# A change to a kernel

A Trainium2 kernel in raw Bass. Each change is traced through the code before it is run; then its result is given, and at the end why.

## The inputs

From the reference program:

~~~python
D_MODEL = 4096
BATCH = 1
SEQ = 256
DEPTH = 1
HEAD_DIM = 128
W_A = D_MODEL // 4
W_B = D_MODEL // 2
W_C = D_MODEL - W_A - W_B
D_MIX = W_A + W_B + W_C
H_A = W_A // HEAD_DIM
DQK_A = HEAD_DIM // 2
DV_A = HEAD_DIM
GATE_CAP = 15.0
H_B = W_B // HEAD_DIM
HKV_B = 4
Q_LORA = 896
IDX_H = 16
IDX_D = 64
TOPK = 256
QBLK = 128
H_C = W_C // HEAD_DIM
DK_C = HEAD_DIM
DV_C = HEAD_DIM
CONV_K = 4
CHUNK = 64
EPS = 1e-6
IN_SPLITS = (H_A * DQK_A, H_A * DQK_A, W_A, H_A, H_A, W_A, W_A,
             Q_LORA, HKV_B * HEAD_DIM, HKV_B * HEAD_DIM, IDX_D, IDX_H, W_B,
             3 * W_C, H_C, H_C, W_C)
N_IN = sum(IN_SPLITS)
kernel_name = "hymba_style_mlstm_dsa_gdn_hybrid"
_drawn_inputs = setup_inputs
def setup_inputs(seed: int = 0) -> dict:
    key = jax.random.key(seed)
    ks = jax.random.split(key, 18)
    f32 = jnp.float32
    L = DEPTH
    def nrm(k, shape, scale):
        return scale * jax.random.normal(k, shape, f32)
    x = jax.random.normal(ks[0], (BATCH, SEQ, D_MODEL), f32)
    norm_g = 1.0 + nrm(ks[1], (L, D_MODEL), 0.02)
    w_in = nrm(ks[2], (L, D_MODEL, N_IN), D_MODEL ** -0.5)
    w_out = nrm(ks[3], (L, D_MIX, D_MODEL), D_MIX ** -0.5)
    m_ib = nrm(ks[4], (L, H_A), 0.1)
    m_fb = 3.0 + nrm(ks[5], (L, H_A), 0.5)
    m_norm_g = 1.0 + nrm(ks[6], (L, W_A), 0.02)
    a_cq_g = 1.0 + nrm(ks[7], (L, Q_LORA), 0.02)
    a_wuq = nrm(ks[8], (L, Q_LORA, W_B), Q_LORA ** -0.5)
    a_wuqi = nrm(ks[9], (L, Q_LORA, IDX_H * IDX_D), Q_LORA ** -0.5)
    a_qn_g = 1.0 + nrm(ks[10], (L, HEAD_DIM), 0.02)
    a_kn_g = 1.0 + nrm(ks[11], (L, HEAD_DIM), 0.02)
    a_ki_g = 1.0 + nrm(ks[12], (L, IDX_D), 0.02)
    a_ki_b = nrm(ks[13], (L, IDX_D), 0.02)
    d_conv_w = nrm(ks[14], (L, CONV_K, 3 * W_C), CONV_K ** -0.5)
    d_a_log = jnp.log(jax.random.uniform(ks[15], (L, H_C), f32, 1.0, 16.0))
    dt = jnp.exp(jax.random.uniform(ks[16], (L, H_C), f32, math.log(1e-3), math.log(1e-1)))
    d_dt_bias = dt + jnp.log(-jnp.expm1(-dt))
    d_norm_g = 1.0 + nrm(ks[17], (L, DV_C), 0.02)
    return {"x": x, "norm_g": norm_g, "w_in": w_in, "w_out": w_out,
            "m_ib": m_ib, "m_fb": m_fb, "m_norm_g": m_norm_g,
            "a_cq_g": a_cq_g, "a_wuq": a_wuq, "a_wuqi": a_wuqi, "a_qn_g": a_qn_g,
            "a_kn_g": a_kn_g, "a_ki_g": a_ki_g, "a_ki_b": a_ki_b,
            "d_conv_w": d_conv_w, "d_a_log": d_a_log, "d_dt_bias": d_dt_bias, "d_norm_g": d_norm_g}
def setup_inputs(seed=0):
    import zlib
    import numpy as np
    out = dict(_drawn_inputs(seed))
    spreads = {}
    factors = {'norm_g': 3.459,
     'm_ib': 8.0,
     'm_norm_g': 8.0,
     'a_cq_g': 7.461,
     'a_qn_g': 8.0,
     'a_kn_g': 8.0,
     'a_ki_g': 7.654,
     'a_ki_b': 8.0,
     'd_norm_g': 8.0}
    for name, (base, spread) in spreads.items():
        noise = np.random.default_rng([zlib.crc32(name.encode()), seed]).standard_normal(out[name].shape)
        drawn = base * np.exp(spread * noise) if base else spread * noise
        out[name] = jnp.asarray(drawn.astype(out[name].dtype))
    for name, factor in factors.items():
        out[name] = (out[name] * factor).astype(out[name].dtype)
    return out
~~~

## The kernel

This version passes the check below. Parts that the changes do not touch are left out, as marked.

~~~python
from contextlib import ExitStack
import concourse.bass as bass
from concourse import mybir
F32 = mybir.dt.float32
F32R = mybir.dt.float32r
BF16 = mybir.dt.bfloat16
ALU = mybir.AluOpType
ACT = mybir.ActivationFunctionType
AX_X = mybir.AxisListType.X
P = 128
D = 4096
SEQ = 256
M = SEQ // P
KT = D // P
HEAD = 128
W_A, W_B, W_C = D // 4, D // 2, D // 4
H_A, H_B, H_C = W_A // HEAD, W_B // HEAD, W_C // HEAD
# ... lines 18 to 24 left out
TOPK = min(256, SEQ // 4)
CONV_K = 4
# ... lines 27 to 44 left out
G_AI, G_AF, G_CB, G_CA, G_KI, G_WI, G_W = 0, 8, 16, 24, 32, 96, 112
R_NORM, R_CQ, R_QN, R_KN, R_KIG, R_KIB, R_MN, R_DN, R_N = 0, 32, 39, 40, 41, 42, 43, 51, 52
N_TAP = CONV_K * 3 * W_C // P
CH = 3 * W_C // P
RAW_BUFS = 4
# ... lines 50 to 55 left out
NEWTON = 3
BLK = 32
NB = P // BLK
# ... lines 59 to 67 stand in the diff
    def block(kind, arg, operand, kts, per, width, matrix, col):
        blocks.append(dict(kind=kind, arg=arg, operand=operand, kts=kts, per=per, width=width, matrix=matrix,
                           col=col))
# ... lines 71 to 73 left out
    for j in range(6):
        project("conv", j, C_CQKV + 512 * j)
    project("gates", 512, C_BCQ + 512, Q_LORA - 512 + G_W)
# ... lines 77 to 102 left out
    woven = [[] for _ in chunks]
    def end(kind, arg=0):
        return next(last[b] for b, x in enumerate(blocks) if x["kind"] == kind and x["arg"] == arg)
    def weave(at, pieces, every=1):
        for piece in pieces:
            woven[at] += [] if piece is None else piece if isinstance(piece, list) else [piece]
            at += every
        return at
    for b, x in enumerate(blocks):
        woven[last[b]].append(("evac", b))
    woven[NX - 1].append(("par", 0))
    for j in range(6):
# ... lines 115 to 121 stand in the diff
        at = weave(at, [("ca", u), None, ("cg", u), None])
    at = weave(at + 5, [("cl", i) for i in range(len(LANE_STEPS))])
    at += 7
    for u in range(len(UNITS)):
        for lv in MERGES:
            at = weave(at, [("ct", (u, lv)), ("cm", (u, lv)), ("cu", (u, lv))])
    for u, (hg, m) in enumerate(UNITS):
        at = weave(at, [("cv", u), ("ck", u) if m == 0 else ("cs", u), ("cr", u), ("co", u), ("cy", u), None])
    at = max(at, end("bkv", 512) + 1)
    at = weave(at, [("bn", 0), None, None, ("bkn", 0), None, None] + [("bt", i) for i in range(4)] + [("bkt", 0)])
    assert at <= end("silu", W_A + 512 * 3) + 1, (at, end("silu", W_A + 512 * 3))
    at = weave(end("bi", 0) + 1, [("bit", 0)] + [("bsc", (0, p)) for p in range(4)])
    at = weave(max(at, end("bi", 1) + 1), [("bit", 1)] + [("bsc", (1, p)) for p in range(4)])
    for m in range(M):
        at = weave(at, [("btk", (m, i)) for i in range(0, TOPK // 8, 3 - m)] + [("bts", (m, 0)), ("bts", (m, 1))])
    assert at <= end("bq", 0) + 1, (at, end("bq", 0))
    for g in range(HKV):
        at = weave(end("bq", g) + 1, [("bqn", g), None, None, ("bqt", g)])
        for v in range(3):
            at = weave(at, [("bs", (g, v)), None, ("bp", (g, v)), ("bo", (g, v))])
# ... lines 142 to 146 left out
    at = end("av", 1) + 2
    for h in range(H_A):
        at = weave(at, [("ae", h), None, None, ("ap", h), None, None, ("ay", h), None])
    at = weave(at + 1, [("yt", i) for i in range(4)], 2)
    assert at <= end("out1", 7), (at, end("out1", 7))
    use, order = 0, {}
# ... lines 153 to 158 left out
def hybrid_kernel(nc, x, norm_g, w_in, w_out, m_ib, m_fb, m_norm_g, a_cq_g, a_wuq, a_wuqi, a_qn_g, a_kn_g,
                  a_ki_g, a_ki_b, d_conv_w, d_a_log, d_dt_bias, d_norm_g, out):
    blocks, chunks, last, woven, _ = plan()
# ... lines 162 to 170 left out
    with ExitStack() as ctx:
        def sb(name, shape, dt=F32, stack=ctx):
            return stack.enter_context(nc.sbuf_tensor(name, shape, dt))
        def sem(name):
            return ctx.enter_context(nc.semaphore(name))
        def region(names):
            with ExitStack() as stack:
                return [sb(n, s, d, stack) for n, s, d in names]
        acc = [[ctx.enter_context(nc.psum_tensor(f"acc{b}{m}", [P, 512], F32)) for m in range(M)] for b in range(2)]
        mix = [ctx.enter_context(nc.psum_tensor(f"mix{b}", [P, 512], F32)) for b in range(4)]
        op_hi = sb("op_hi", [P, KT, SEQ], F32R)
        op_lo = sb("op_lo", [P, KT, SEQ], F32R)
        w_raw = sb("w_raw", [P, RAW_BUFS, 1024])
        w_hi = sb("w_hi", [P, SPLIT_BUFS, 1024], F32R)
        w_lo = sb("w_lo", [P, SPLIT_BUFS, 1024], F32R)
        _, csq_hi, _, csq_lo = region([("y_0", [P, W_A + 1024], F32), ("csq_hi", [P, 2, 512], F32R),
                                       ("y_1", [P, D - 1024], F32), ("csq_lo", [P, 2, 512], F32R)])
        y = sb("y", [P, M, D])
# ... lines 189 to 202 stand in the diff
        hcol = sb("hcol", [8, 8])
        eps = sb("eps", [P, 1])
        ssq = sb("ssq", [P, M, NX // M])
        rstd = sb("rstd", [P, M])
        newton = sb("newton", [P, 8])
        newton2 = ssq[:, 0, :]
        newton_act = sb("newton_act", [P, 1])
        st = sb("st", [P, 48])
        kiT = sb("kiT", [P, SEQ])
        xs, norm_in = region([("xs", [P, M, D], F32), ("norm_in", [P, P], F32)])
        _, par_in, tap_in = region([("xs_", [P, M, D + P], F32), ("par_in", [P, P], F32), ("tap_in", [P, P], F32)])
        cT, c_kb, c_gam, c_vk, c_bt = region(
            [("cT", [P, CH, SEQ], F32), ("c_kb", [P, 4, P], F32), ("c_gam", [P, 4, P], F32),
# ... lines 216 to 221 stand in the diff
        lanes = len(UNITS) * 4 * NB
        lane_a = c_vk[0:lanes].rearrange("p i a c -> p (i a c)").rearrange("p (r c) -> p r c", r=BLK)
        lane_u = kv[0:lanes, 0, :].rearrange("p (r c) -> p r c", r=BLK)
        lane_t = c_gam[0:lanes].rearrange("p a c -> p (a c)")
        lane_in_dram = nc.dram_tensor("lane_in_dram", (M, 2 * 4, NB, BLK, BLK), F32)
        lane_out_dram = nc.dram_tensor("lane_out_dram", (M, 2 * 4, NB, BLK, BLK), F32)
        def lane_blocks(col, m, k):
            rows_k = slice(k * BLK, k * BLK + BLK)
            return y[rows_k, m, col:col + 1024].rearrange("r (s c) -> r s c", c=P)[:, :, rows_k]
        kdup = kv[:, 1, 512:512 + SEQ].rearrange("p (m d) -> p m d", m=M)
        cq_hi, cq_lo, qs, b_sq, b_qT, b_kT, sc, b_s, b_p, b_pT, top8 = region(
            [("cq_hi", [P, QKT, SEQ], F32R), ("cq_lo", [P, QKT, SEQ], F32R), ("qs", [P, M, 512], F32),
# ... lines 234 to 241 stand in the diff
        norm_in_ready = sem("norm_in_ready")
        x_ready = [sem(f"x_ready{q}") for q in range(len(X_PARTS))]
# ... lines 244 to 259 left out
        az_ready = sem("az_ready")
        g_act = sem("g_act")
# ... lines 262 to 269 stand in the diff
        c_sq = sem("c_sq")
        c_sq_lo = sem("c_sq_lo")
        c_r = sem("c_r")
        c_nd = sem("c_nd")
# ... lines 274 to 286 left out
        b_score = sem("b_score")
        bq_norm = sem("bq_norm")
# ... lines 289 to 294 stand in the diff
        y_hi_ready = sem("y_hi_ready")
        x_again = [sem(f"x_again{n}") for n in range(D // 512)]
# ... lines 297 to 301 left out
        def raw_dmas(c):
# ... lines 303 to 305 left out
            dst = w_raw[:, c % RAW_BUFS, 0:n * blk["width"]].rearrange("p (k n) -> p k n", k=n)
            src = matrix[blk["matrix"]][:, k0:k0 + n, :]
            if blk["kind"] == "gates":
                g0 = blk["width"] - G_W
                return [(dst[:, :, g:g + w], src[:, :, col:col + w]) for g, col, w in
# ... lines 311 to 319 left out
        def bank(use):
            return mix[use % 4]
        def wait_filled(eng, use):
            eng.wait_ge(filled[use % 4], use // 4 + 1)
        def wait_emptied(eng, use):
            if use >= 4:
                eng.wait_ge(emptied[use % 4], use // 4)
# ... lines 327 to 330 left out
        use_of = {(name, arg): U0 + use for slot in woven for name, arg, use in slot}
        def wait_read(eng, name, arg, i=0):
            use = use_of[name, arg] + i
            eng.wait_ge(emptied[use % 4], use // 4 + 1)
# ... lines 335 to 351 left out
        def _(sp):
# ... lines 353 to 355 left out
            def weights(c):
                if c >= RAW_BUFS:
                    sp.wait_ge(lo_ready, c - RAW_BUFS + 1)
                for dst, src in raw_dmas(c):
                    sp.dma_start(dst, src).then_inc(raw_ready[c % RAW_BUFS], 16)
# ... lines 361 to 387 left out
        def _(pool):
            steps = [0]
            def step(ins):
                steps[0] += 1
                ins.then_inc(pool_step, 1)
                pool.wait_ge(pool_step, steps[0])
            def select(view, op, fill, base, pattern, cm):
                step(nc.gpsimd.affine_select(out=view, in_=view, compare_op=op, fill=fill, base=base,
                                             pattern=pattern, channel_multiplier=cm))
            step(nc.gpsimd.memset(ident[:], 0.0))
            select(ident[:], ALU.not_equal, 1.0, 0, [[-1, P]], 1)
# ... lines 399 to 406 stand in the diff
            select(cap[:], ALU.is_ge, -BIG, 0, [[-1, P]], 1)
            step(nc.gpsimd.memset(low[:], 0.0))
            select(low[:], ALU.is_ge, NEG, 0, [[-1, P]], 1)
            step(nc.gpsimd.memset(level[:], 0.0))
            for i, lv in enumerate(MERGES):
# ... lines 412 to 415 left out
                select(v, ALU.is_ge, 0.0, -b, [[-2 * b, n], [0, b]], 1)
                select(v, ALU.is_ge, 0.0, 2 * b - 1, [[2 * b, n], [0, b]], -1)
            nc.gpsimd.engine_nop().then_inc(const_ready, 1)
            pool.wait_ge(c_sq_lo, 8)
            step(nc.gpsimd.memset(lane_u, 0.0))
            step(nc.gpsimd.memset(lane_u.rearrange("p r c -> p (r c)")[:, 0:BLK * BLK:BLK + 1], 1.0))
# ... lines 422 to 428 stand in the diff
                                   lane_blocks(W_A, m, k)).then_inc(lane_stored, 16)
            pool.wait_ge(lane_stored, 16 * M * NB)
# ... lines 431 to 436 left out
            for m in range(M):
                for k in range(NB):
# ... lines 439 to 444 stand in the diff
                        wait_read(pool, "yt", i)
                pool.dma_start(out_acc(n), x_dram[:, :, 512 * n:512 * n + 512]).then_inc(x_again[n], 16)
# ... lines 447 to 451 left out
        def _(pe):
            def end_fill(ins, use):
                ins.then_inc(filled[use % 4], 1)
            def turn(dst, src, n=P):
                return nc.tensor.transpose(dst, src, ident[0:n, 0:n])
            def chunk(c):
# ... lines 458 to 463 left out
                hi, lo = {"h": (op_hi, op_lo), "cq": (cq_hi, cq_lo), "y": (op_hi, op_lo)}[blk["operand"]]
# ... lines 465 to 470 left out
                for i, kt, ms in order:
# ... lines 472 to 476 left out
                    if blk["kind"] in ("out1", "out2") and blk["arg"] == 0:
                        wait_read(pe, "yt", kt // 2)
                    for m in ms:
                        o = acc[b % 2][m][:, 0:w]
                        tok = slice(m * P, m * P + P)
# ... lines 482 to 493 left out
            def gt(_, use):
                wait_stored(pe, "gates", 512)
# ... lines 496 to 504 left out
            def gb(_, use):
# ... lines 506 to 510 left out
            def kx(_, use):
# ... lines 512 to 515 left out
                end_fill(ins, use)
            def conv(i, use):
                wait_stored(pe, "conv", i // 2)
# ... lines 519 to 523 left out
                end_fill(ins, use)
            def cn(i, use):
                pe.wait_ge(c_sq_lo, i + 1)
# ... lines 527 to 557 stand in the diff
                if lv == MERGES[0]:
                    pe.wait_ge(c_u_ready, 16 * M * NB)
                else:
                    wait_read(pe, "cu", (u, lv - 1))
# ... lines 562 to 564 left out
                end_fill(ins, use)
            def heads4(use, lhs, rhs, n=P):
# ... lines 567 to 569 left out
                end_fill(ins, use)
            def cm(arg, use):
                u, lv = arg
                wait_read(pe, "ct", arg)
                heads4(use, lambda a: c_at[u][:, a, :], lambda a: c_gam[:, a, 0:P // 2], P // 2)
            def cu(arg, use):
                u, lv = arg
                wait_read(pe, "cm", arg)
                heads4(use, lambda a: c_kb[:, a, :], lambda a: halves(c_u[u][:, a, :], lv)[:, :, 1, :], P // 2)
            def cv(u, use):
                hg, m = UNITS[u]
# ... lines 581 to 584 left out
            def ck(u, use):
                hg, m = UNITS[u]
# ... lines 587 to 590 left out
            def cs(u, use):
                hg, m = UNITS[u]
                wait_read(pe, "co", u - 1, 1)
                heads4(use, lambda a: cT[:, 8 + 4 * hg + a, m * P:m * P + P], lambda a: c_s[:, a, :])
            def cr(u, use):
                wait_read(pe, "cu", (u, MERGES[-1]))
                wait_read(pe, "cv" if UNITS[u][1] == 0 else "cs", u)
                heads4(use, lambda a: c_u[u][:, a, :], lambda a: c_v[:, a, :])
            def co(u, use):
                hg, m = UNITS[u]
                wait_read(pe, "cr", u)
                heads4(use, lambda a: c_bt[:, u, a, :], lambda a: c_v[:, a, :])
                if m == 0:
                    wait_read(pe, "ck", u)
# ... lines 605 to 631 left out
            def bsc(arg, use):
                j, p = arg
                wait_read(pe, "kx", 0)
                wait_read(pe, "bit", j, p // 2)
                for s in range(2):
                    half = slice(64 * s, 64 * s + 64)
# ... lines 638 to 666 left out
            def bo(arg, use):
# ... lines 668 to 675 left out
                end_fill(ins, use)
            def at(j, use):
                wait_stored(pe, "aqk", j)
                turn8(use, a_s)
            def ae(h, use):
                half = slice(64 * (h % 2), 64 * (h % 2) + 64)
# ... lines 682 to 700 stand in the diff
                w = HEAD + 1
                b = bank(use)
                nc.tensor.matmul(b[:, 0:w], a_p[:, 0:P], a_v[:, 0, h, :], start=True, stop=True)
                nc.tensor.matmul(b[:, 256:256 + w], a_p[:, P:2 * P], a_v[:, 0, h, :], start=True, stop=False)
                end_fill(nc.tensor.matmul(b[:, 256:256 + w], a_p[:, 2 * P:3 * P], a_v[:, 1, h, :], start=False,
                                          stop=True), use)
            def yt(i, use):
                if i < 4:
                    pe.wait_ge(a_y, H_A)
                elif i < 12:
                    wait_read(pe, "bo", (HKV - 1, 2))
                else:
                    pe.wait_ge(c_y, len(UNITS))
# ... lines 714 to 718 left out
                end_fill(ins, use)
            def par_columns(_, use):
                pe.wait_ge(par_in_ready, PAR_DMAS)
                wait_emptied(pe, use)
# ... lines 723 to 729 stand in the diff
                use = 1 + i
                pe.wait_ge(x_ready[i if i < 2 else i // 2 + 1], 16)
# ... lines 732 to 736 left out
                end_fill(ins, use)
            pe.wait_ge(const_ready, 1)
            pe.wait_ge(norm_in_ready, 16)
            end_fill(turn(bank(0)[:, 0:R_CQ], norm_in[0:R_CQ, :], R_CQ), 0)
# ... lines 741 to 752 left out
        def _(act):
            steps = [0]
            func = nc.scalar.activation
            def step(ins):
                steps[0] += 1
                ins.then_inc(act_step, 1)
                act.wait_ge(act_step, steps[0])
            def done_bank(ins, use):
                ins.then_inc(emptied[use % 4], 1)
            def split_hi(c):
# ... lines 763 to 771 left out
                func(split_ap(w_hi, c), w_raw[:, c % RAW_BUFS, 0:n], ACT.Copy).then_inc(hi_ready, 1)
            def evac(b, _):
# ... lines 774 to 779 left out
                if kind in ("silu", "ao", "az"):
                    for m in range(M):
                        dst = acc[b % 2][m][:] if kind == "az" else y[:, m, arg:arg + 512]
# ... lines 783 to 790 left out
                for m in range(M):
                    src = acc[b % 2][m][:, 0:w]
                    if kind == "gates":
                        func(small[:, m, :], src[:, w - G_W:w], ACT.Copy, scale=rstd[:, m:m + 1])
                        dst, src = y[:, m, arg:arg + w - G_W], src[:, 0:w - G_W]
                    elif kind == "conv":
                        dst = conv_stage(arg)[:, m, :]
                    elif kind == "cq":
                        dst = y[:, m, 0:w]
                    elif kind == "bkv":
                        dst = kv[:, m, arg:arg + w]
                    elif kind in ("bi", "bq"):
                        dst = qs[:, m, :]
                    elif kind == "aqk":
                        dst = a_s[:, m, :]
                    else:
                        dst = a_v[:, m, 4 * arg:4 * arg + 4, 0:HEAD]
                        src = src.rearrange("p (h d) -> p h d", h=4)
# ... lines 809 to 815 left out
            def gt(_, use):
# ... lines 817 to 819 left out
                func(rows[:, 0, :], b[0:8, 0:SEQ], ACT.Tanh, bias=hcol[:, 4:5], scale=1 / GATE_CAP).then_inc(g_act, 1)
# ... lines 821 to 826 left out
                func(rows[:, 3, :], b[0:8, 0:SEQ], ACT.Exp, scale=-1.0).then_inc(g_act, 1)
                ins = func(rows[:, 2, :], b[0:8, SEQ:2 * SEQ], ACT.Identity, bias=hcol[:, 3:4])
                done_bank(ins, use + 1)
                act.wait_ge(emptied[(use + 1) % 4], (use + 1) // 4 + 1)
                func(rows[:, 1, :], rows[:, 1, :], ACT.Ln, bias=1.0).then_inc(g_act, 1)
            def g2(_, use):
                act.wait_ge(g_dve, 1)
                step(func(rows[:, 4, :], rows[:, 4, :], ACT.Exp, scale=-1.0))
                func(rows[:, 4, :], rows[:, 4, :], ACT.Ln, bias=1.0).then_inc(g_act, 1)
            def g4(_, use):
                act.wait_ge(g_dve, 2)
                func(rows[:, 5, 0:P], rows[:, 2, 0:P], ACT.Exp, bias=rows[:, 2, P - 1:P], scale=-1.0).then_inc(
                    g_rows, 1)
                act.wait_ge(g_dve, 3)
                func(rows[:, 4, :], rows[:, 4, :], ACT.Exp).then_inc(g_rows, 1)
# ... lines 842 to 851 stand in the diff
                for j in range(2):
                    c = 2 * i + j
                    ins = func(cT[:, c, :], bank(use)[:, j * SEQ:j * SEQ + SEQ], ACT.Copy,
                               scale=par[:, R_N + 3 * CH + c:R_N + 3 * CH + c + 1])
                ins.then_inc(conv_y, 1)
                wait_read(act, "conv", i)
                t = cT[:, 2 * i:2 * i + 2, :].rearrange("p c t -> p (c t)")
                func(t, t, ACT.Silu).then_inc(conv_ready, 1)
            def csq(i, use):
# ... lines 861 to 863 left out
                step(func(c_square(i), cT[:, 2 * i:2 * i + 2, :].rearrange("p c t -> p (c t)"), ACT.Square))
                if i >= 2:
                    wait_filled(act, use_of["cn", i - 2])
                func(csq_hi[:, i % 2, :], c_square(i), ACT.Copy).then_inc(c_sq, 1)
            def cn(i, use):
                wait_filled(act, use)
                done_bank(func(c_norm(i), bank(use)[:], ACT.Ln, bias=eps[:]), use)
            def ce(i, use):
                wait_read(act, "cn", i)
# ... lines 873 to 882 stand in the diff
                lv = arg[1]
                done_bank(func(c_gam[:, :, 0:P // 2].rearrange("p a (j r) -> p a j r", r=1 << lv),
                               halves4(bank(use)[:], lv)[:, :, :, 0, :], ACT.Copy), use)
            def cv(u, use):
                hg, m = UNITS[u]
                wait_filled(act, use)
                for a in range(4):
                    ins = func(c_v[:, a, :], bank(use)[:, a * P:a * P + P], ACT.Copy,
                               scale=gcol[:, 2 + m, 4 * hg + a:4 * hg + a + 1])
                done_bank(ins, use)
            def ck(u, use):
                hg, m = UNITS[u]
                wait_filled(act, use)
                for a in range(4):
                    ins = func(c_kd[:, a, :], bank(use)[:, a * P:a * P + P], ACT.Copy,
# ... lines 898 to 902 left out
            def co(u, use):
                hg, m = UNITS[u]
# ... lines 905 to 916 left out
            def bn(_, use):
                wait_stored(act, "cq")
                wait_stored(act, "gates", 512)
# ... lines 920 to 931 left out
            def head_norms(n):
                for m in range(M):
                    src = kv[:, m, 0:512] if n == 0 else qs[:, m, :]
                    func(b_sq[:, m * 512:m * 512 + 512], src, ACT.Square).then_inc(b_sq_ready, 1)
# ... lines 936 to 966 left out
            def bs(arg, use):
# ... lines 968 to 970 left out
                for i in range(n):
                    ins = func(b_p[:, i * w:i * w + w], b_s[:, i * w:i * w + w], ACT.Exp,
                               bias=st[:, 24 + i:25 + i], scale=HEAD ** -0.5, accum_out=st[:, 28 + i:29 + i])
                ins.then_inc(b_exp, 1)
            def bp(arg, use):
                wait_filled(act, use)
                done_bank(func(b_pT[:].rearrange("p a b -> p (a b)"), bank(use)[:], ACT.Copy), use)
            def at(j, use):
                dst = (a_qT, a_kT)[j]
                for i in range(2):
                    wait_filled(act, use + i)
# ... lines 982 to 988 stand in the diff
                wait_read(act, "ap", h)
                for m in range(M):
                    ins = func(a_sq[:], a_h[:, m, :], ACT.Square, accum_out=st[:, 36 + m:37 + m])
# ... lines 992 to 994 left out
            def yt(i, use):
                wait_filled(act, use)
                for j in range(2):
                    kt = 2 * i + j
                    gain = y_gain(kt)
# ... lines 1000 to 1006 stand in the diff
                use = 1 + i
                wait_filled(act, use)
                for j in range(2):
                    kt = 2 * i + j
                    ins = func(op_hi[:, kt, :], bank(use)[:, j * SEQ:j * SEQ + SEQ], ACT.Copy,
                               scale=par[:, R_NORM + kt:R_NORM + kt + 1])
# ... lines 1013 to 1020 left out
            func(newton_act[:], ident[:, 0:1], ACT.Copy)
# ... lines 1022 to 1026 left out
            for c in range(len(chunks)):
# ... lines 1028 to 1031 left out
                if c < NX - 1:
                    x_square(c)
                    if c == NX - 2:
# ... lines 1035 to 1037 left out
                        func(hcol[:, 6:7], hcol[:, 2:3], ACT.Exp).then_inc(head_ready, 1)
# ... lines 1039 to 1043 left out
        def _(dve):
            steps = [0]
            vec = nc.vector
            def step(ins, but=0):
                steps[0] += 1
                ins.then_inc(dve_step, 1)
                dve.wait_ge(dve_step, steps[0] - but)
            def done_bank(ins, use):
                ins.then_inc(emptied[use % 4], 1)
            def split_lo(c):
                dve.wait_ge(hi_ready, c + 1)
                n = len(chunks[c][1]) * blocks[chunks[c][0]]["width"]
                vec.tensor_tensor(split_ap(w_lo, c), w_raw[:, c % RAW_BUFS, 0:n], split_ap(w_hi, c).bitcast(F32),
                                  ALU.subtract).then_inc(lo_ready, 1)
            def evac(b, _):
# ... lines 1059 to 1069 left out
                elif kind == "out2" and b == len(blocks) - 1:
                    for m in range(M):
                        dve.wait_ge(*((last_half, 1) if m == 0 else (acc_ready, b + 1)))
                        vec.tensor_tensor(out_acc(arg)[:, m, :], acc[b % 2][m][:], out_acc(arg)[:, m, :],
                                          ALU.add).then_inc(last_out, 1)
# ... lines 1075 to 1082 left out
                elif kind == "az":
                    dve.wait_ge(az_ready, arg // 512 + 1)
                    wait_stored(dve, "ao", arg)
                    for m in range(M):
                        dst = y[:, m, arg:arg + 512]
# ... lines 1088 to 1105 left out
            def g1(_, use):
# ... lines 1107 to 1109 left out
                wait_read(dve, "gt", 0, 1)
                vec.scalar_tensor_tensor(rows[:, 4, :], rows[:, 2, :], -1.0, rows[:, 2, :], ALU.mult,
                                         ALU.max).then_inc(g_dve, 1)
            def g3(_, use):
# ... lines 1114 to 1116 left out
                for m in range(M):
                    tok = slice(m * P, m * P + P)
# ... lines 1119 to 1122 left out
                ins.then_inc(g_dve, 1)
                dve.wait_ge(g_dve, 2)
                step(vec.tensor_tensor_scan(rows[:, 4, :], ones[0:8, 0:1].bitcast(F32).to_broadcast([8, SEQ]), rows[:, 1, :], 0.0,
                                            ALU.mult, ALU.add))
                step(vec.scalar_tensor_tensor(rows[:, 0, :], rows[:, 0, :], GATE_CAP, rows[:, 4, :], ALU.mult,
                                              ALU.add))
                step(vec.tensor_tensor_scan(rows[:, 1, :], rows[:, 0, :], rows[:, 0, :], 0.0, ALU.max, ALU.max))
                step(vec.tensor_scalar(rows[:, 1, :], rows[:, 1, :], -1.0, None, ALU.mult))
                vec.tensor_tensor(rows[:, 4, :], rows[:, 4, :], rows[:, 1, :], ALU.add).then_inc(g_dve, 1)
            def gb(_, use):
                wait_filled(dve, use)
                done_bank(vec.tensor_copy(gcol[:].rearrange("p a b -> p (a b)"), bank(use)[:, 0:72]), use)
                dve.wait_ge(emptied[use % 4], use // 4 + 1)
                vec.tensor_scalar(gder[:, 0:2, :], gcol[:, 0:2, :], -1.0, None, ALU.mult).then_inc(g_cols, 1)
# ... lines 1137 to 1147 stand in the diff
                    step(vec.tensor_scalar(small[:, m, G_WI:G_WI + IDX_H], small[:, m, G_WI:G_WI + IDX_H],
                                           IDX_H ** -0.5 * IDX_D ** -0.5, None, ALU.mult))
                    step(vec.bn_stats(st[:, 32:38], small[:, m, G_KI:G_KI + IDX_D]))
# ... lines 1151 to 1153 left out
            def kr(_, use):
                rsqrt_mean(st[:, 20:22], 1)
            def kd(_, use):
                for m in range(M):
                    for i in range(2):
                        ins = vec.tensor_scalar(kdup[:, m, i * IDX_D:(i + 1) * IDX_D], small[:, m, G_KI:G_KI + IDX_D],
                                                st[:, 18 + m:19 + m], st[:, 20 + m:21 + m], ALU.subtract, ALU.mult)
                ins.then_inc(k_dup, 1)
            def kx(_, use):
# ... lines 1163 to 1166 left out
            def conv(i, use):
                dve.wait_ge(conv_y, i + 1)
                for d in range(1, CONV_K):
                    for j in range(2):
                        c = 2 * i + j
                        row = R_N + (CONV_K - 1 - d) * CH + c
# ... lines 1173 to 1176 left out
                done_bank(ins, use)
            def csq(i, use):
                dve.wait_ge(c_sq, i + 1)
                vec.tensor_tensor(csq_lo[:, i % 2, :], c_square(i), csq_hi[:, i % 2, :].bitcast(F32),
                                  ALU.subtract).then_inc(c_sq_lo, 1)
            def ce(i, use):
                dve.wait_ge(c_r, i + 1)
                g = c_norm(i)
                t = cT[:, 2 * i:2 * i + 2, :].rearrange("p c t -> p (c t)")
                if i < 4:
                    ins = vec.scalar_tensor_tensor(t, t, HEAD ** -0.5, g, ALU.mult, ALU.mult)
                else:
                    ins = vec.tensor_tensor(t, t, g, ALU.mult)
                ins.then_inc(c_nd, 1)
# ... lines 1191 to 1210 stand in the diff
                    dve.wait_ge(lane_loaded, 16)
                for j in LANE_STEPS[i]:
# ... lines 1213 to 1215 left out
                    step(vec.tensor_tensor(t, lane_a[:, 0:j, j:j + 1].to_broadcast([lanes, j, w]),
                                           lane_u[:, j:j + 1, j:BLK].to_broadcast([lanes, j, w]), ALU.mult))
                    ins = vec.tensor_tensor(done, done, t, ALU.subtract)
# ... lines 1219 to 1222 left out
            def cm(arg, use):
# ... lines 1224 to 1231 left out
            def cu(arg, use):
# ... lines 1233 to 1238 left out
            def cs(u, use):
                hg, m = UNITS[u]
                wait_filled(dve, use)
                wait_read(dve, "cv", u)
# ... lines 1243 to 1247 left out
            def co(u, use):
                hg, m = UNITS[u]
# ... lines 1250 to 1258 left out
            def cy(u, use):
                hg, m = UNITS[u]
                rsqrt_mean(st[:, 0:4], HEAD)
                for a in range(4):
                    h = 4 * hg + a
                    dst = y[:, m, W_A + W_B + h * P:W_A + W_B + h * P + P]
# ... lines 1265 to 1358 left out
            def bo(arg, use):
# ... lines 1360 to 1362 left out
                for i in range(4 if v == 0 else 2):
                    h = 4 * g + (i if v == 0 else 2 * v - 2 + i)
                    dst = y[:, m, W_A + h * P:W_A + h * P + P]
                    ins = vec.scalar_tensor_tensor(dst, bank(use)[:, i * P:i * P + P], st[:, 28 + i:29 + i], dst,
                                                   ALU.mult, ALU.mult)
                done_bank(ins, use)
            def at(j, use):
# ... lines 1370 to 1381 stand in the diff
                step(vec.tensor_copy(st[:, 40:42], b2[:, :, HEAD]))
                step(vec.scalar_tensor_tensor(st[:, 40:42], st[:, 40:42], -1.0, st[:, 40:42], ALU.mult, ALU.max))
                step(vec.tensor_tensor(st[:, 40:42], st[:, 40:42], gcol[:, 7:9, h], ALU.max))
                step(vec.reciprocal(st[:, 40:42], st[:, 40:42]))
                for m in range(M):
                    ins = vec.tensor_scalar(a_h[:, m, :], b2[:, m, 0:HEAD], st[:, 40 + m:41 + m], None, ALU.mult)
                    if m == 0:
                        step(ins)
                done_bank(ins, use)
            def ay(h, use):
                dve.wait_ge(a_ss, h + 1)
                rsqrt_mean(st[:, 36:38], HEAD)
                for m in range(M):
                    dst = y[:, m, h * P:h * P + P]
                    ins = vec.scalar_tensor_tensor(dst, a_h[:, m, :], st[:, 36 + m:37 + m], dst, ALU.mult, ALU.mult)
# ... lines 1397 to 1400 left out
            def yt(i, use):
                y_done[0] += 1
                dve.wait_ge(y_hi_ready, y_done[0])
                for j in range(2):
                    kt = 2 * i + j
                    gain = y_gain(kt)
                    src, hi = bank(use)[:, j * SEQ:j * SEQ + SEQ], op_hi[:, kt, :].bitcast(F32)
                    if gain is None:
                        ins = vec.tensor_tensor(op_lo[:, kt, :], src, hi, ALU.subtract)
                    else:
                        ins = vec.scalar_tensor_tensor(op_lo[:, kt, :], src, gain, hi, ALU.mult, ALU.subtract)
                done_bank(ins, use)
            def par_columns(_, use):
# ... lines 1414 to 1420 stand in the diff
                use = 1 + i
                dve.wait_ge(x_hi_ready, i + 1)
                for j in range(2):
                    kt = 2 * i + j
                    ins = vec.scalar_tensor_tensor(op_lo[:, kt, :], bank(use)[:, j * SEQ:j * SEQ + SEQ],
                                                   par[:, R_NORM + kt:R_NORM + kt + 1], op_hi[:, kt, :].bitcast(F32),
                                                   ALU.mult, ALU.subtract)
                done_bank(ins, use)
            wait_filled(dve, 0)
            done_bank(vec.tensor_copy(par[:, 0:R_CQ], bank(0)[:, 0:R_CQ]), 0)
# ... lines 1431 to 1468 left out
~~~

## The check

Each version is built for the chip and then run in the instruction-level simulator with its race detector on. The run must end, and the outputs must be finite and agree with the reference within bounds. A version can fail by a data race, a semaphore race, a deadlock, NaN or inf, wrong values, a read of memory that it has not written, or a refusal by the build. The simulator fills memory that was never written with NaN and refuses most reads of bytes that still belong to an earlier tile.

## Change 1, to the kernel above

~~~diff
--- before.py
+++ after.py
@@ -59,9 +59,9 @@
 MERGES = (5, 6)
 LANE_STEPS = [list(range(BLK - 1, 0, -1))[i:i + 2] for i in range(0, BLK - 1, 2)]
 UNITS = [(hg, m) for hg in range(H_C // 4) for m in range(M)]
-USES = {"par": 2, "gt": 2, "gb": 1, "kx": 1, "conv": 1, "cn": 1, "ca": 2, "cg": 2, "ct": 1, "cm": 1, "cu": 1, "cv": 1,
+USES = {"par": 2, "gt": 2, "gb": 1, "kx": 1, "conv": 1, "cn": 1, "cg": 2, "ct": 1, "cm": 1, "cu": 1, "cv": 1,
         "ck": 1, "cs": 1, "cr": 1, "co": 2, "bt": 1, "bkt": 2, "bit": 2, "bsc": 2, "bqt": 2, "bs": 1, "bp": 1,
-        "bo": 1, "at": 2, "ae": 2, "ap": 1, "yt": 1}
+        "bo": 1, "at": 2, "ae": 1, "ap": 1, "yt": 1}
 def plan():
     wide = 2
     blocks = []
@@ -115,7 +115,7 @@
         at = weave(end("conv", j) + 2, [("conv", 2 * j), ("conv", 2 * j + 1)], 6)
     for i in range(10):
         at = weave(at, [([("csq", i)] if i < 8 else []) + ([("cn", i - 2)] if i > 1 else [])])
-    g_end = weave(max(at, end("gates", 512) + 2), [(name, 0) for name in ("gt", "g1", "g2", "g3", "g4", "gb", "gs")], 2)
+    g_end = weave(max(at, end("gates", 512) + 2), [(name, 0) for name in ("gt", "g1", "g2", "g3", "g4", "gb")], 2)
     at = max(weave(at + 1, [("ce", i) for i in range(8)]), g_end)
     weave(at + 4, [("kn", 0), ("kr", 0), ("kd", 0), ("kx", 0)], 3)
     for u in range(len(UNITS)):
@@ -189,14 +189,12 @@
         kv = sb("kv", [P, M, 1024])
         ident = sb("ident", [P, P])
         ones = sb("ones", [P, P], F32R)
-        sel = sb("sel", [8, 8, P], F32R)
         level = sb("level", [P, len(MERGES), P], BF16)
         tri = sb("tri", [P, 2, P], BF16)
         cap = sb("cap", [P, P], BF16)
         low = sb("low", [P, P], BF16)
         par = sb("par", [P, R_N + N_TAP])
         small = sb("small", [P, M, G_W])
-        rows_r, = region([("rows_r", [8, 6, SEQ], F32R)])
         rows = sb("rows", [8, 6, SEQ])
         gcol = sb("gcol", [P, 9, 8])
         gder = sb("gder", [P, 6, 8])
@@ -216,6 +214,12 @@
              ("c_vk", [P, 2, 4, P], F32), ("c_bt", [P, len(UNITS), 4, P], F32)])
         c_v, c_kd = c_vk[:, 0], c_vk[:, 1]
         c_s = c_kd
+        c_keys, c_gams = [c_kb, c_v], [c_gam, c_kd]
+        rows_dram = nc.dram_tensor("rows_dram", (3, 8, SEQ), F32)
+        def c_spread(row, u):
+            hg, m = UNITS[u]
+            src = rows_dram[row, 4 * hg:4 * hg + 4, m * P:m * P + P]
+            return src.unsqueeze(0).to_broadcast([P, 4, P])
         def unit_in_y(col):
             return [y[:, m, col + 512 * hg:col + 512 * hg + 512].rearrange("p (a c) -> p a c", a=4) for hg, m in UNITS]
         c_at, c_u = unit_in_y(W_A), unit_in_y(W_A + 1024)
@@ -234,8 +238,8 @@
              ("b_sq", [P, 1024], F32), ("b_qT", [P, 4, SEQ], F32), ("b_kT", [P, HKV, SEQ], F32),
              ("sc", [P, 3 * P], F32), ("b_s", [P, 512], F32), ("b_p", [P, 512], F32),
              ("b_pT", [P, 4, P], F32), ("top8", [P, 8], F32)])
-        a_s, a_qT, a_kT, a_v, a_m, a_p, a_h, a_sq, acc0 = region(
-            [("a_s", [P, M, 512], F32), ("a_qT", [P, 4, SEQ], F32), ("a_kT", [P, 4, SEQ], F32),
+        a_rows, a_s, a_qT, a_kT, a_v, a_m, a_p, a_h, a_sq, acc0 = region(
+            [("a_rows", [P, H_A, SEQ], F32), ("a_s", [P, M, 512], F32), ("a_qT", [P, 4, SEQ], F32), ("a_kT", [P, 4, SEQ], F32),
              ("a_v", [P, M, H_A, HEAD + 1], F32), ("a_m", [P, 3 * P], F32), ("a_p", [P, 3 * P], F32),
              ("a_h", [P, M, P], F32), ("a_sq", [P, P], F32), ("acc0", [P, M, W_A], F32)])
         par_in_ready = sem("par_in_ready")
@@ -262,8 +266,10 @@
         g_dve = sem("g_dve")
         g_rows = sem("g_rows")
         g_cols = sem("g_cols")
-        g_hi = sem("g_hi")
-        g_split = sem("g_split")
+        rows_kept = sem("rows_kept")
+        c_rows_ready = sem("c_rows_ready")
+        c_scaled = sem("c_scaled")
+        a_rows_ready = sem("a_rows_ready")
         k_dup = sem("k_dup")
         conv_y = sem("conv_y")
         conv_ready = sem("conv_ready")
@@ -289,6 +295,7 @@
         b_max = sem("b_max")
         b_exp = sem("b_exp")
         a_one = sem("a_one")
+        a_masked = sem("a_masked")
         a_exp = sem("a_exp")
         a_y = sem("a_y")
         a_ss = sem("a_ss")
@@ -399,8 +406,6 @@
             nc.gpsimd.engine_nop().then_inc(const_ready, 1)
             step(nc.gpsimd.memset(ones[:].bitcast(F32), 1.0))
             step(nc.gpsimd.memset(eps[:], EPS))
-            step(nc.gpsimd.memset(sel[:].bitcast(F32), 0.0))
-            select(sel[:], ALU.not_equal, 1.0, 0, [[-1, 8], [0, P]], 1)
             step(nc.gpsimd.memset(tri[:], 0.0))
             select(tri[:, 0, :], ALU.is_ge, NEG, 0, [[1, P]], -1)
             step(nc.gpsimd.memset(cap[:], BIG))
@@ -422,7 +427,16 @@
             wait_read(pool, "cn", 7)
             for m in range(M):
                 step(nc.gpsimd.memset(y[:, m, W_A + 1024:W_A + 2048], 0.0))
-            wait_read(pool, "cg", len(UNITS) - 1)
+            pool.wait_ge(g_dve, 3)
+            pool.dma_start(rows_dram[:].rearrange("r h t -> h r t"), rows[:, 1:4, :]).then_inc(rows_kept, 16)
+            pool.wait_ge(rows_kept, 16)
+            pool.wait_ge(c_nd, 4)
+            for u in range(len(UNITS)):
+                if u >= 2:
+                    wait_read(pool, "cg", u - 2, 1)
+                pool.dma_start(c_keys[u % 2][:], c_spread(2, u)).then_inc(c_rows_ready, 16)
+                pool.dma_start(c_gams[u % 2][:], c_spread(1, u)).then_inc(c_rows_ready, 16)
+            wait_read(pool, "cg", len(UNITS) - 1, 1)
             for m in range(M):
                 for k in range(NB):
                     pool.dma_start(lane_in_dram[m, :, k].rearrange("s r c -> r s c"),
@@ -439,6 +453,7 @@
                     pool.dma_start(lane_blocks(W_A + 1024, m, k),
                                    lane_out_dram[m, :, k].rearrange("s r c -> r s c")).then_inc(c_u_ready, 16)
             wait_read(pool, "bo", (HKV - 1, 2))
+            pool.dma_start(a_rows[:], rows_dram[0].unsqueeze(0).to_broadcast([P, H_A, SEQ])).then_inc(a_rows_ready, 16)
             for n in range(D // 512):
                 if 512 * n == W_A:
                     for i in range(12, 16):
@@ -527,31 +542,16 @@
                 wait_emptied(pe, use)
                 nc.tensor.matmul(bank(use)[:], ones[:], csq_hi[:, i % 2, :], start=True, stop=False)
                 end_fill(nc.tensor.matmul(bank(use)[:], ones[:], csq_lo[:, i % 2, :], start=False, stop=True), use)
-            def spread(o, h, hi, lo):
-                nc.tensor.matmul(o, sel[:, h, :], hi, start=True, stop=False)
-                return nc.tensor.matmul(o, sel[:, h, :], lo, start=False, stop=True)
-            def ca(u, use):
-                hg, m = UNITS[u]
-                pe.wait_ge(g_split, 1)
-                for a in range(4):
-                    i = a // 2
-                    if a % 2 == 0:
-                        wait_emptied(pe, use + i)
-                    ins = spread(bank(use + i)[:, (a % 2) * SEQ:(a % 2) * SEQ + SEQ], 4 * hg + a,
-                                 rows_r[:, 4:6, m * P:m * P + P], rows_r[:, 2:4, m * P:m * P + P])
-                    if a % 2:
-                        end_fill(ins, use + i)
             def cg(u, use):
                 hg, m = UNITS[u]
                 tok = slice(m * P, m * P + P)
-                for i in range(2):
-                    wait_read(pe, "ca", u, i)
+                pe.wait_ge(c_scaled, u + 1)
                 for i in range(2):
                     wait_emptied(pe, use + i)
                     for a in range(4):
                         h = 4 * hg + a
                         ins = nc.tensor.matmul(bank(use + i)[:, a * P:a * P + P], cT[:, 8 + h, tok],
-                                               c_kb[:, a, :] if i == 0 else cT[:, h, tok], start=True, stop=True)
+                                               c_keys[u % 2][:, a, :] if i == 0 else cT[:, h, tok], start=True, stop=True)
                     end_fill(ins, use + i)
             def ct(arg, use):
                 u, lv = arg
@@ -682,19 +682,13 @@
                 for i in range(2):
                     wait_read(pe, "at", 0, i)
                     wait_read(pe, "at", 1, i)
-                for i in range(2):
-                    wait_emptied(pe, use + i)
-                    b = bank(use + i)
-                    if i == 0:
-                        ins = spread(b[:, 0:SEQ], h, rows_r[:, 0, :], rows_r[:, 1, :])
-                    else:
-                        nc.tensor.matmul(b[:, 0:SEQ], a_kT[half, h // 2, 0:P], a_qT[half, h // 2, :], start=True,
-                                         stop=True)
-                        ins = nc.tensor.matmul(b[:, SEQ:3 * P], a_kT[half, h // 2, P:SEQ],
-                                               a_qT[half, h // 2, P:SEQ], start=True, stop=True)
-                    end_fill(ins, use + i)
+                wait_emptied(pe, use)
+                b = bank(use)
+                nc.tensor.matmul(b[:, 0:SEQ], a_kT[half, h // 2, 0:P], a_qT[half, h // 2, :], start=True, stop=True)
+                end_fill(nc.tensor.matmul(b[:, SEQ:3 * P], a_kT[half, h // 2, P:SEQ], a_qT[half, h // 2, P:SEQ],
+                                          start=True, stop=True), use)
             def ap(h, use):
-                wait_read(pe, "ae", h, 1)
+                wait_read(pe, "ae", h)
                 pe.wait_ge(a_one, 1)
                 wait_stored(pe, "av", 1)
                 wait_emptied(pe, use)
@@ -723,7 +717,7 @@
                 end_fill(turn(bank(use)[:, 0:R_N - R_CQ], par_in[0:R_N - R_CQ, :], R_N - R_CQ), use)
                 wait_emptied(pe, use + 1)
                 end_fill(turn(bank(use + 1)[:, 0:N_TAP], tap_in[0:N_TAP, :], N_TAP), use + 1)
-            pieces = dict(par=par_columns, gt=gt, gb=gb, kx=kx, conv=conv, cn=cn, ca=ca, cg=cg, ct=ct, cm=cm, cu=cu, cv=cv, ck=ck,
+            pieces = dict(par=par_columns, gt=gt, gb=gb, kx=kx, conv=conv, cn=cn, cg=cg, ct=ct, cm=cm, cu=cu, cv=cv, ck=ck,
                           cs=cs, cr=cr, co=co, bt=bt, bkt=bkt, bit=bit, bsc=bsc, bqt=bqt, bs=bs, bp=bp, bo=bo,
                           at=at, ae=ae, ap=ap, yt=yt)
             def x_columns(i):
@@ -842,10 +836,6 @@
             def gb(_, use):
                 act.wait_ge(g_cols, 1)
                 func(gder[:, 2:4, :], gcol[:, 0:2, :], ACT.Exp).then_inc(g_cols, 1)
-            def gs(_, use):
-                wait_filled(act, use_of["gb", 0])
-                func(rows_r[:, 0, :], rows[:, 1, :], ACT.Copy)
-                func(rows_r[:, 4:6, :], rows[:, 2:4, :], ACT.Copy).then_inc(g_hi, 1)
             def conv(i, use):
                 wait_read(act, "par", 0, 1)
                 wait_filled(act, use)
@@ -873,10 +863,10 @@
                 func(c_norm(i), c_norm(i), ACT.Exp, scale=-0.5).then_inc(c_r, 1)
             def ca(u, use):
                 hg, m = UNITS[u]
-                wait_read(act, "ca", u, 1)
+                act.wait_ge(c_scaled, u + 1)
                 act.wait_ge(g_cols, 3)
                 for a in range(4):
-                    ins = func(c_gam[:, a, :], c_gam[:, a, :], ACT.Exp, bias=gder[:, m, 4 * hg + a:4 * hg + a + 1])
+                    ins = func(c_gams[u % 2][:, a, :], c_gams[u % 2][:, a, :], ACT.Exp, bias=gder[:, m, 4 * hg + a:4 * hg + a + 1])
                 ins.then_inc(c_gam_ready, 1)
             def ct(arg, use):
                 wait_filled(act, use)
@@ -982,7 +972,7 @@
                     done_bank(func(dst[:, 2 * i:2 * i + 2, :].rearrange("p a b -> p (a b)"), bank(use + i)[:],
                                    ACT.Copy, scale=(DQK ** -0.5, 1.0)[j]), use + i)
             def ae(h, use):
-                wait_read(act, "ae", h)
+                act.wait_ge(a_masked, h + 1)
                 func(a_m[:, 0:SEQ], a_m[:, 0:SEQ], ACT.Exp, bias=gcol[:, 5, h:h + 1])
                 func(a_m[:, SEQ:3 * P], a_m[:, SEQ:3 * P], ACT.Exp, bias=gcol[:, 6, h:h + 1]).then_inc(a_exp, 1)
             def ap(h, use):
@@ -1000,7 +990,7 @@
                     ins = func(op_hi[:, kt, :], bank(use)[:, j * SEQ:j * SEQ + SEQ], ACT.Copy,
                                scale=1.0 if gain is None else gain)
                 ins.then_inc(y_hi_ready, 1)
-            pieces = dict(evac=evac, gt=gt, g2=g2, g4=g4, gb=gb, gs=gs, conv=conv, csq=csq, cn=cn, ce=ce, ca=ca, ct=ct, cv=cv,
+            pieces = dict(evac=evac, gt=gt, g2=g2, g4=g4, gb=gb, conv=conv, csq=csq, cn=cn, ce=ce, ca=ca, ct=ct, cv=cv,
                           ck=ck, cr=cr, co=co, bn=bn, bt=bt, bkn=bkn, bqn=bqn, bkt=bkt, bit=bit, bsc=bsc, bqt=bqt,
                           bs=bs, bp=bp, at=at, ae=ae, ap=ap, yt=yt)
             def x_hi(i):
@@ -1137,11 +1127,6 @@
                 dve.wait_ge(g_cols, 2)
                 vec.scalar_tensor_tensor(gder[:, 4:6, :], gcol[:, 2:4, :], -1.0, gder[:, 2:4, :], ALU.mult,
                                          ALU.mult).then_inc(g_cols, 1)
-            def gs(_, use):
-                dve.wait_ge(g_hi, 1)
-                vec.tensor_tensor(rows_r[:, 1, :], rows[:, 1, :], rows_r[:, 0, :].bitcast(F32), ALU.subtract)
-                vec.tensor_tensor(rows_r[:, 2:4, :], rows[:, 2:4, :], rows_r[:, 4:6, :].bitcast(F32),
-                                  ALU.subtract).then_inc(g_split, 1)
             def kn(_, use):
                 wait_stored(dve, "gates", 512)
                 for m in range(M):
@@ -1191,20 +1176,17 @@
             def ca(u, use):
                 hg, m = UNITS[u]
                 dve.wait_ge(c_nd, 8)
-                for i in range(2):
-                    wait_filled(dve, use + i)
-                    pair = slice(2 * i, 2 * i + 2)
-                    b = bank(use + i)[:].rearrange("p (a r s) -> p a r s", a=2, r=2)
-                    k = 8 + 4 * hg + 2 * i
-                    vec.tensor_tensor(c_kb[:, pair, :], b[:, :, 1, :], cT[:, k:k + 2, m * P:m * P + P], ALU.mult)
-                    done_bank(vec.tensor_tensor(c_gam[:, pair, :], b[:, :, 0, :],
-                                                tri[:, 0:1, :].to_broadcast([P, 2, P]), ALU.add), use + i)
+                dve.wait_ge(c_rows_ready, 32 * (u + 1))
+                key, gam = c_keys[u % 2][:], c_gams[u % 2][:]
+                k = 8 + 4 * hg
+                vec.tensor_tensor(key, key, cT[:, k:k + 4, m * P:m * P + P], ALU.mult)
+                vec.tensor_tensor(gam, gam, tri[:, 0:1, :].to_broadcast([P, 4, P]), ALU.add).then_inc(c_scaled, 1)
             def cg(u, use):
                 dve.wait_ge(c_gam_ready, u + 1)
                 for i, dst in enumerate((c_at[u], c_bt[:, u])):
                     wait_filled(dve, use + i)
-                    done_bank(vec.tensor_tensor(dst, bank(use + i)[:].rearrange("p (a b) -> p a b", a=4), c_gam[:],
-                                                ALU.mult), use + i)
+                    done_bank(vec.tensor_tensor(dst, bank(use + i)[:].rearrange("p (a b) -> p a b", a=4),
+                                                c_gams[u % 2][:], ALU.mult), use + i)
                     dve.wait_ge(emptied[(use + i) % 4], (use + i) // 4 + 1)
             def cl(i, use):
                 if i == 0:
@@ -1370,12 +1352,12 @@
                 if j == 0:
                     vec.memset(a_v[:, :, :, HEAD:HEAD + 1], 1.0).then_inc(a_one, 1)
             def ae(h, use):
+                dve.wait_ge(a_rows_ready, 16)
+                vec.tensor_tensor(a_m[:, 0:SEQ], a_rows[:, h, :], tri[:].rearrange("p a b -> p (a b)"), ALU.add)
+                vec.tensor_tensor(a_m[:, SEQ:3 * P], a_rows[:, h, P:SEQ], tri[:, 0, :], ALU.add).then_inc(a_masked, 1)
+                dve.wait_ge(a_exp, h + 1)
                 wait_filled(dve, use)
-                vec.tensor_tensor(a_m[:, 0:SEQ], bank(use)[:, 0:SEQ], tri[:].rearrange("p a b -> p (a b)"), ALU.add)
-                done_bank(vec.tensor_tensor(a_m[:, SEQ:3 * P], bank(use)[:, P:SEQ], tri[:, 0, :], ALU.add), use)
-                dve.wait_ge(a_exp, h + 1)
-                wait_filled(dve, use + 1)
-                done_bank(vec.tensor_tensor(a_p[:], bank(use + 1)[:, 0:3 * P], a_m[:], ALU.mult), use + 1)
+                done_bank(vec.tensor_tensor(a_p[:], bank(use)[:, 0:3 * P], a_m[:], ALU.mult), use)
             def ap(h, use):
                 wait_filled(dve, use)
                 b2 = bank(use)[:].rearrange("p (m c) -> p m c", m=M)
@@ -1414,7 +1396,7 @@
                 for i, (c0, n) in enumerate(((R_CQ, R_N - R_CQ), (R_N, N_TAP))):
                     wait_filled(dve, use + i)
                     done_bank(vec.tensor_copy(par[:, c0:c0 + n], bank(use + i)[:, 0:n]), use + i)
-            pieces = dict(par=par_columns, evac=evac, g1=g1, g3=g3, gb=gb, gs=gs, kn=kn, kr=kr, kd=kd, kx=kx, conv=conv, csq=csq, ce=ce, ca=ca, cg=cg, cl=cl, cm=cm, cu=cu, cs=cs,
+            pieces = dict(par=par_columns, evac=evac, g1=g1, g3=g3, gb=gb, kn=kn, kr=kr, kd=kd, kx=kx, conv=conv, csq=csq, ce=ce, ca=ca, cg=cg, cl=cl, cm=cm, cu=cu, cs=cs,
                           co=co, cy=cy, bn=bn, bt=bt, bkn=bkn, bqn=bqn, bsc=bsc, btk=btk, bts=bts, bs=bs, bo=bo, at=at, ae=ae, ap=ap, ay=ay,
                           yt=yt)
             def x_lo(i):
~~~

### Trace

1. Hunks in order.
- `USES`: "ca" loses its two mix banks, "ae" goes from 2 to 1; "gs" leaves the weave.
- `sel` and `rows_r` go. `c_keys`, `c_gams`, `rows_dram` (3, 8, 256) and `c_spread` come.
- `a_rows` [P, 8, 256] is put at the front of the "a" region.
- Semaphores `g_hi`, `g_split` go; `rows_kept`, `c_rows_ready`, `c_scaled`, `a_rows_ready`, `a_masked` come.
- Pool: no `sel` fill; a store of `rows[:, 1:4, :]`, eight broadcast loads for the units, later one load of `a_rows`.
- PE: `spread` and `ca` go; `cg` waits on `c_scaled`; `ae` fills one bank.
- ACT: `gs` goes; `ca` and `ae` wait on the new semaphores and `ca` uses `c_gams[u % 2]`.
- DVE: `gs` goes; `ca` and the additions into `a_m` in `ae` work in SBUF; `cg` multiplies by `c_gams[u % 2]`.

2. Are the stored rows final and mapped rightly? The Pool waits `g_dve` >= 3. `g1` gives 1, the `ins` in `g3` gives 2, and the last `tensor_tensor` on row 4 gives 3. Row 1 is negated in a `step` before that third increment. Row 2 is read by ACT `g4` after `g_dve` 2. Some writes of row 2 are in left-out lines of `g3`, and of row 3 in left-out lines of `g1`, but these come before the second increment of `g_dve` on the DVE. Later, `g4` writes only rows 5 and 4.
DRAM row 0 is row 1, row 1 is row 2, row 2 is row 3. The removed matmul put row 2 at `r=0` (gam) and row 3 at `r=1` (key). `c_spread(1, u)` goes to gam and `c_spread(2, u)` to key, so the mapping agrees. The store is followed by `pool.wait_ge(rows_kept, 16)`, which orders the DRAM reads behind it.

3. Operands. `c_spread` gives [4, 128], unsqueezed and broadcast to [128, 4, 128]; each destination is [128, 4, 128]. All are F32, so nothing casts, and a zero step stands only on the source, which the Trainium skill's DMA page permits. The DVE operands of `ca` are SBUF tensors from partition 0: `key`, four columns of `cT`, `tri` broadcast to [P, 4, P]. `a_rows[:, h, :]` is [128, 256] against the flattened `tri` of 2·128. These fit.

4. Units: `H_C` = 8 and `M` = 2, so `UNITS` has four entries: (0,0), (0,1), (1,0), (1,1). Units 0 and 2 use `c_kb`/`c_gam`, units 1 and 3 use `c_v`/`c_kd`. Is a buffer overwritten early? For u=2 the Pool runs `wait_read(pool, "cg", 0, 1)`. That bank is emptied by the DVE multiply that reads `c_gams[0]`, after the first fill, whose matmuls read `c_keys[0]`, was waited for. For u=3 the same holds with cg 1. `lane_a`, which lies in `c_vk`, is loaded behind the wait on the last cg. No overwrite appears. Whether `c_nd` >= 4 frees the initial contents turns on `c_norm`, whose lines are left out.

5. The count on `c_rows_ready`. The Pool runs, per unit, two loads that each end in `.then_inc(c_rows_ready, 16)`. The only gate in the loop is `if u >= 2:`.
u=0: two loads issued, worth 32. u=1: no wait, two more loads issued at once, worth another 32. So four DMAs can be in flight with one semaphore, 64 increments in all.
The DVE in `ca(0)` runs `dve.wait_ge(c_rows_ready, 32 * (u + 1))`, that is >= 32.
Can 32 be reached without unit 0's loads both complete? The Trainium skill's DMA page says each of the 16 engines posts its own increment when its share lands, and that engines finish independently. It warns that two DMAs in flight on one semaphore may satisfy the earlier wait through the later DMA's early increments, and asks for one semaphore per in-flight slot. Being on one Pool queue does not order completions.
For example, 14 increments of each unit-0 load plus 4 from unit-1 loads make 32 with four shares of unit 0 missing. Nothing printed between the issues of u=0 and u=1 waits on `c_rows_ready`.

6. Could `dve.wait_ge(c_nd, 8)` save it? The Pool starts its loads after `c_nd` >= 4 and several other waits, none of which relates `c_nd` 8 to the landing of the loads. It delays the DVE but orders no DMA. The suspicion stands.

7. A middle trip, u=1. `ca(1)` waits for 64. The weave puts `cg(0)` before `ca(1)`. When `cg(0)` empties its second bank, the Pool may issue u=2, whose loads also increment `c_rows_ready`. The DVE may still be at its wait for 64, so increments of unit 2 can meet it too. The same repeats for u=2 with unit 3. The last, u=3, needs 128, the whole total, and is sound. Three of the four waits are ambiguous.

8. Two other semaphores that sum several DMAs wait for the total: `pool.wait_ge(lane_stored, 16 * M * NB)` and `pe.wait_ge(c_u_ready, 16 * M * NB)`. `x_again` is one semaphore per n. So the partial wait on `c_rows_ready` differs in kind from those.

9. Chain after the load. The DVE multiplies key, adds to gam, and the second op increments `c_scaled`. PE `cg` waits `c_scaled` >= u+1 before reading keys; VectorE is strict FIFO, so the key write precedes. ACT `ca` waits the same and then `g_cols` 3, and increments `c_gam_ready`; DVE `cg` waits for it. No cycle: the Pool needs cg 0, which needs only unit 0's loads.

10. `ae`: the DVE adds into `a_m` and increments `a_masked`; ACT waits h+1 and applies Exp in place, then `a_exp`; the DVE waits h+1, then the bank, and writes `a_p`. PE fills columns 0:256 and 256:384 of one bank, and `ap` waits `wait_read(pe, "ae", h)`. One use matches `USES`. Reuse of `a_m` at h+1 follows the DVE's own read through `ap(h)`: PE fills its bank behind `wait_read(pe, "ae", h)`, and the DVE waits for that bank.

11. Space. Region "a": 8192 + 3·4096 + 8256 + 2·1536 + 1024 + 512 + 8192 = 41536 bytes. Region "c": 24576 + 2048 + 2048 + 4096 + 8192 = 40960. Growth is 576 bytes against 4096 freed by `sel`; `rows_r` was a freed region under `rows`, so it saves nothing. The sum fits.

12. Shift of the "a" tiles. `a_v` moves from 12288 to 20480, onto part of `b_sq`, `b_qT` and `b_kT` (22528 to 30720). The evacuation waits and the placement of "at" are in left-out lines, so whether they still cover `b_kT` stays open. `a_rows` itself is loaded after the last "bo" is read.

13. Weighing. The shared `c_rows_ready` comes first in the run and holds on every schedule as a wait that different increments can meet: 32 is awaited while 64 are outstanding. The overlap of `a_v` is later and only possible. Values, if all loads land, are right. The forecast is a semaphore race at `ca` for the first unit.

Verdict before the run: it fails with a semaphore race (chance of passing: 12 in 100).

### Result

The version failed with a semaphore race.

~~~text
SemaphoreRace: DVE (I-12533) waits for semaphore $143 c_rows_ready >= 32, which can be met by Pool (I-1257) (incremented it to 16), Pool (I-1258) (incremented it to 32) and also by Pool (I-1259) (incremented it to 48), Pool (I-1260) (incremented it to 64): on hardware the wait may pass after either.
~~~

## Trying a fix

Step 5 found it: DVE in `ca(0)` awaits `c_rows_ready` >= 32 while Pool I-1257 and I-1258 (to 32) and I-1259 and I-1260 (to 64) are all in flight. Step 7 covers the next two units. Each unit needs its own semaphore, awaited for its total of 32.

~~~diff
--- before.py
+++ after.py
@@ -268,5 +268,5 @@
         g_cols = sem("g_cols")
         rows_kept = sem("rows_kept")
-        c_rows_ready = sem("c_rows_ready")
+        c_rows_ready = [sem(f"c_rows_ready{u}") for u in range(len(UNITS))]
         c_scaled = sem("c_scaled")
         a_rows_ready = sem("a_rows_ready")
@@ -435,6 +435,6 @@
                 if u >= 2:
                     wait_read(pool, "cg", u - 2, 1)
-                pool.dma_start(c_keys[u % 2][:], c_spread(2, u)).then_inc(c_rows_ready, 16)
-                pool.dma_start(c_gams[u % 2][:], c_spread(1, u)).then_inc(c_rows_ready, 16)
+                pool.dma_start(c_keys[u % 2][:], c_spread(2, u)).then_inc(c_rows_ready[u], 16)
+                pool.dma_start(c_gams[u % 2][:], c_spread(1, u)).then_inc(c_rows_ready[u], 16)
             wait_read(pool, "cg", len(UNITS) - 1, 1)
             for m in range(M):
@@ -1177,5 +1177,5 @@
                 hg, m = UNITS[u]
                 dve.wait_ge(c_nd, 8)
-                dve.wait_ge(c_rows_ready, 32 * (u + 1))
+                dve.wait_ge(c_rows_ready[u], 32)
                 key, gam = c_keys[u % 2][:], c_gams[u % 2][:]
                 k = 8 + 4 * hg
~~~

Each semaphore receives exactly two increments of 16, so 32 can only mean that both loads of that unit have landed, and no other unit can fill the count. Three more semaphores are needed, which likely fits. The remaining risks are faults hidden so far: the reach of `c_norm` behind `c_nd` >= 4, and `a_v` now over `b_qT` and `b_kT`, whose ordering rests on left-out lines. A pass is more likely than not. Chance of passing: 77 in 100.

The patched version passed the check.

The run confirms that the race is gone and that no second fault showed; the patched version was not run on a chip. The patch cures the fault and keeps both buffers and all eight loads; it gives up only three more semaphores. "Each unit needs its own semaphore" is too strong: one per buffer would do, because unit 2's loads follow `wait_read(pool, "cg", u - 2, 1)`. The forecast's doubts about `c_norm` and `a_v` rested on left-out lines.

## Why change 1 failed

The deciding rule is in the Trainium skill's DMA page: a DMA's engines post their increments independently, so two DMAs in flight on one semaphore can satisfy an earlier wait. Before the change no load stood here: matmuls through `spread` filled banks, and `wait_filled` guarded them.

A chip could be harmed too: the skill page reports stale partitions observed on trn2 in one test program with this pattern, and here the DVE could multiply stale keys.

The trace in hindsight. Step 5 decided it, and steps 6 and 7 hold with it. The recount of step 5 holds: 14 + 14 + 4 = 32, with four shares missing. Step 11's sums, 41536 and 40960, hold too.

Step 4 left open whether `c_nd` >= 4 frees the buffers, and step 12 whether the moved `a_v` clears `b_kT`; both rested on left-out lines. The patched version keeps the loop's start gate and the region layout, so the simulator's pass closes both there; a chip was not run.

To carry over. When several DMAs increment one semaphore, check each wait on it for increments that it does not count. Such an increment is safe when it is ordered after the wait, or after the increments that the wait counts. If it is ordered after neither, wait for the total, add the missing order, or use separate semaphores. One per buffer slot is enough where the slot's next load is ordered after the wait for its last one.
